# A change to a kernel

A Trainium2 kernel in raw Bass. Each change is traced through the code before it is run; then its result is given, and at the end why.

## The inputs

From the reference program:

~~~python
D_MODEL = 2048
BATCH = 1
SEQ = 256
DEPTH = 1
PLE_DIM = 256
ATTN_WIDTH = D_MODEL // 2
CONV_WIDTH = D_MODEL - ATTN_WIDTH
HEAD_DIM = 64
N_Q_HEADS = ATTN_WIDTH // HEAD_DIM
N_KV_HEADS = 4
GQA_GROUP = N_Q_HEADS // N_KV_HEADS
KV_WIDTH = N_KV_HEADS * HEAD_DIM
WINDOW = 128
BLOCK = 128
ROT_DIM = HEAD_DIM // 4
ROPE_THETA = 500000.0
CONV_K = 3
CONV_GROUPS = 16
EPS = 1e-6
NEG_INF = -1e30
SEG_WIDTHS = (ATTN_WIDTH, KV_WIDTH, KV_WIDTH, ATTN_WIDTH,
              CONV_WIDTH, CONV_WIDTH, CONV_WIDTH, CONV_WIDTH)
IN_WIDTH = sum(SEG_WIDTHS)
SPLITS = [int(v) for v in np.cumsum(SEG_WIDTHS)[:-1]]
RNN_WIDTH = D_MODEL
RNN_BLOCKS = 16
CONV_WIDTH_2 = 4
RG_C = 8.0
N_HEADS = 16
HEAD_DIM_2 = D_MODEL // N_HEADS
KV_RANK = 512
IDX_HEADS = 16
IDX_DIM = 64
TOPK_MAX = 256
Q_BLOCK = 128
PEER_HEADS = 8
PEER_KEYS = 128
PEER_EXPERTS = PEER_KEYS * PEER_KEYS
PEER_QDIM = 256
PEER_TOPK = 16
PEER_CHUNK = 128
IN_WIDTH_2 = sum(SPLITS_2)
_drawn_inputs = setup_inputs
def setup_inputs(seed=0):
    out = dict(first_inputs(seed))
    for name, value in second_inputs(seed + 1).items():
        if name != "x":
            out[name + "_2"] = value
    return out
def setup_inputs(seed=0):
    import zlib
    import numpy as np
    out = dict(_drawn_inputs(seed))
    spreads = {}
    factors = {'q_norm_gain': 8.0,
     'k_norm_gain': 7.057,
     'attn_sinks': 53.744,
     'ple_gate_norm_gain': 4.661,
     'b_ple_gate': 6.616,
     'ple_norm_gain': 2.919,
     'rg_ba_2': 19.215,
     'rg_bx_2': 11.25,
     'kv_norm_g_2': 3.786,
     'idx_ln_g_2': 2.86,
     'idx_ln_b_2': 4.422,
     'conv_b_2': 3.045,
     'norm_ffn_g_2': 3.527}
    for name, (base, spread) in spreads.items():
        noise = np.random.default_rng([zlib.crc32(name.encode()), seed]).standard_normal(out[name].shape)
        drawn = base * np.exp(spread * noise) if base else spread * noise
        out[name] = __import__('jax').numpy.asarray(drawn.astype(out[name].dtype))
    for name, factor in factors.items():
        out[name] = (out[name] * factor).astype(out[name].dtype)
    return out
~~~

## The kernel

This version passes the check below. Parts that the changes do not touch are left out, as marked.

~~~python
from contextlib import ExitStack, contextmanager
import numpy as np
import concourse.bass as bass
from concourse import mybir
F32 = mybir.dt.float32
F32R = mybir.dt.float32r
U32 = mybir.dt.uint32
ALU = mybir.AluOpType
ACT = mybir.ActivationFunctionType
X_AXIS = mybir.AxisListType.X
P = 128
S = 256
TT = S // P
D = 2048
KT = D // P
# ... lines 16 to 18 left out
NEG = -1e30
TAKEN = -3e38
QH, KVH, HD = 16, 4, 64
GROUP = QH // KVH
ATTN_W = QH * HD
KV_W = KVH * HD
QKVG_W = 2 * ATTN_W + 2 * KV_W
CONV_J = (D - ATTN_W) // P
# ... lines 27 to 72 left out
class Steps:
# ... lines 74 to 78 left out
    def wait(self):
        self.eng.wait_ge(self.sem, self.offset + self.n)
    @contextmanager
    def turns(self, i, per, count):
        base = self.n
        self.offset = i * per
        yield
        assert self.n - base == per, (self.n - base, per)
        self.offset = 0
        self.n = base + per * count
def build(nc, stream, x, p_t, rows, consts, params, rg_w, ukv, keys_t, out):
    ctx = ExitStack()
    with ctx:
# ... lines 92 to 99 left out
        act_hi = act2[:, :, 0, :]
        act_lo = act2[:, :, 1, :]
# ... lines 102 to 124 left out
        banks = [ctx.enter_context(nc.psum_tensor(f"bank{i}", [P, 512], F32)) for i in range(8)]
# ... lines 126 to 129 left out
        def c(name):
            return cst[:, CONST[name][0]:CONST[name][1]]
        def pa(name):
            return par[:, PARAM[name][0]:PARAM[name][1]]
        ident = c("ident")
# ... lines 135 to 138 left out
        ZT = at(12288, TT * QKVG_W).rearrange("p (t n) -> p t n", t=TT)
        ple_row = at(12288, D)
        gate_row = at(12288, D)
        MIXT = at(17408, KT * S).rearrange("p (k n) -> p k n", k=KT)
# ... lines 143 to 147 left out
        YM = at(26880, TT * ATTN_W).rearrange("p (t n) -> p t n", t=TT)
        SC = at(28928, GROUP * 2 * P)
        ET = at(29952, GROUP * 2 * P)
# ... lines 151 to 153 left out
        CC = at(31488, S)
        CU = at(31744, S + 4)
        CY = at(32004, S)
        CG = at(32260, S)
        CS = at(8192, S)
        CH = at(8448, S)
        CB = at(8704, S)
# ... lines 161 to 234 left out
        esum = stat[:, 76:80]
        esink = stat[:, 80:84]
        rec = stat[:, 84:88]
# ... lines 238 to 277 left out
        act_hi_ready = sem("act_hi_ready")
        act_lo_ready = sem("act_lo_ready")
# ... lines 280 to 290 left out
        conv_gate = sem("conv_gate")
        conv_gate_used = sem("conv_gate_used")
        low_ready = sem("low_ready")
        summed = sem("summed")
        conv_h_used = sem("conv_h_used")
        conv_b_used = sem("conv_b_used")
# ... lines 297 to 300 left out
        exps = sem("exps")
        probs_turned = sem("probs_turned")
        probs_kept = sem("probs_kept")
        mixed = sem("mixed")
        mix_used = sem("mix_used")
        ym_turned = sem("ym_turned")
# ... lines 307 to 388 left out
        def split_hi(act, pair, half, odd, first=False, units=(0, 1)):
            for u in units:
# ... lines 391 to 394 left out
                act.activation(w_hi[:, s, :], raw[:, s, :], ACT.Copy).then_inc(hi_ready, 1)
        def split_lo(dve, pair, half, odd, first=False, units=(0, 1)):
            for u in units:
# ... lines 398 to 401 left out
                dve.tensor_tensor(w_lo[:, s, :], raw[:, s, :], w_hi[:, s, :].bitcast(F32),
                                  ALU.subtract).then_inc(lo_ready, 1)
        def ahead(split, eng, part, i, per, k, units=(0, 1)):
            base = FIRST[part] + k + 2
            split(eng, i * per + base, i * (per // 2) + base // 2, base % 2, units=units)
        def pair_of(part, i, per, k):
            return i * per + (FIRST[part] + k)
        def columns_out(pe, pair, odd, out_ap, units=(0, 1), fills=None):
            for u in units:
                if fills and u == 1:
                    pe.wait_ge(act_lo_ready, fills * KT)
                s = unit_slot(odd, u)
                pe.wait_ge(lo_ready, 2 * pair + u + 1)
                for kk in range(8):
                    k = 8 * u + kk
                    hi = w_hi[:, s, kk * P:(kk + 1) * P]
                    lo = w_lo[:, s, kk * P:(kk + 1) * P]
                    pe.matmul(out_ap, hi, act_hi[:, k, :], start=(k == 0), stop=False)
# ... lines 420 to 425 stand in the diff
            for u in units:
                if fills and u == 1:
                    pe.wait_ge(act_lo_ready, fills * KT)
                s = unit_slot(odd, u)
                pe.wait_ge(hi_ready, 2 * pair + u + 1)
                for kk in range(8):
                    k = 8 * u + kk
                    pe.matmul(bank[:, :], w_hi[:, s, kk * P:(kk + 1) * P],
                              act2[:, k, :, :].rearrange("p a n -> p (a n)"), start=(k == 0), stop=False)
                if u and between:
                    between()
                pe.wait_ge(lo_ready, 2 * pair + u + 1)
                for kk in range(8):
                    k = 8 * u + kk
                    mm = pe.matmul(bank[:, 0:S], w_lo[:, s, kk * P:(kk + 1) * P], act_hi[:, k, :], start=False,
                                   stop=(k == KT - 1))
                mm.then_inc(unit_done, 1)
        def low_half(act, dest, bank):
            act.activation(dest, bank[:, S:2 * S], ACT.Copy).then_inc(low_ready, 1)
        def add_halves(dve, dest, bank, block):
            dve.wait_ge(low_ready, block + 1)
            dve.tensor_tensor(dest, dest, bank[:, 0:S], ALU.add).then_inc(summed, 1)
        def wait_summed(eng, block):
            eng.wait_ge(summed, block + (SUMMED_AT_START + 1))
        def tokens_out(pe, part, i, per, k0, outs, fills, acts=None, units=range(8)):
            high, low = acts or (act_hi, act_lo)
            for uu in units:
                if uu == 4 and fills:
                    pe.wait_ge(act_lo_ready, fills * KT)
                pair = pair_of(part, i, per, k0 + uu // 2)
                s = unit_slot((FIRST[part] + k0 + uu // 2) % 2, uu % 2)
                pe.wait_ge(lo_ready, 2 * pair + uu % 2 + 1)
                for kk in range(2):
                    k = 2 * uu + kk
                    hi = w_hi[:, s, kk * 512:(kk + 1) * 512]
                    lo = w_lo[:, s, kk * 512:(kk + 1) * 512]
                    for t in range(TT):
                        a_hi = high[:, k, t * P:(t + 1) * P]
                        a_lo = low[:, k, t * P:(t + 1) * P]
                        pe.matmul(outs[t], a_hi, hi, start=(k == 0), stop=False)
                        pe.matmul(outs[t], a_hi, lo, start=False, stop=False)
                        mm = pe.matmul(outs[t], a_lo, hi, start=False, stop=(k == KT - 1))
                mm.then_inc(unit_done, 1)
        primed = [y_made, z_saved, early_ready, scored, rg_done, logits_made, hot2, hot_used, conv_b_used,
                  conv_h_used, conv_gate_used, qi_scored, rel_used, xc_ready, th_used, gr_used, head_mixed, ps_made,
                  ps_used, act_ready, qkvg_taken_s, qkvg_taken_v, probs_kept, mix_used, added, gated, rel_ready,
# ... lines 472 to 474 left out
        def _(sp):
# ... lines 476 to 487 left out
            with sp.Fori(1, UNITS // SLOTS) as q:
# ... lines 489 to 504 left out
        def _(pool):
# ... lines 506 to 512 left out
            with pool.Fori(0, TT) as t:
                with pool.Fori(0, KVH) as g:
                    u = t * KVH + g
# ... lines 516 to 520 left out
            with pool.Fori(0, KT) as j:
                wait_summed(pool, block_of("rnn", j, 2, 0))
# ... lines 523 to 527 left out
            wait_summed(pool, block_of("rnn", KT - 1, 2, 1))
            with pool.Fori(0, H2) as h:
                pool.wait_ge(logits_made, h + 1)
                pool.tensor_copy(QS2, QT2[:, bass.ds(h, 1), :].rearrange("p o n -> p (o n)")).then_inc(q_staged, 1)
                for n in range(2):
                    wait_summed(pool, block_of("heads", h, 2, n))
# ... lines 534 to 560 left out
        def _(act):
# ... lines 562 to 576 left out
            def keep_hi(n, gain):
                for k in range(KT):
                    act.wait_ge(turned, n * KT + k + 1)
                    act.activation(act_hi[:, k, :], banks[k % 8][:, 0:S], ACT.Copy, scale=gain[:, k:k + 1])\
                       .then_inc(act_hi_ready, 1)
            def keep_hi_tiles(n, gain, high, b):
                for pair in range(2):
                    act.wait_ge(turned, n * KT + 4 * b + 2 * pair + 2)
                    for kk in range(2):
                        k = 4 * b + 2 * pair + kk
                        act.activation(high[:, k, :], banks[4 + 2 * (b % 2) + pair][:, kk * S:(kk + 1) * S], ACT.Copy,
                                       scale=gain[:, k:k + 1]).then_inc(act_hi_ready, 1)
            act.wait_ge(pt_ready, 16)
            act.activation(act_hi[:, 0:2, :], PT.rearrange("p (k n) -> p k n", k=2), ACT.Copy).then_inc(ple_taken, 1)
# ... lines 591 to 593 left out
            for cb in range(4):
                act.wait_ge(unit_done, cb + 1)
                act.activation(E[:, 0, cb * 512:(cb + 1) * 512], banks[2 * cb][:, :], ACT.Copy).then_inc(ple_taken, 1)
            ahead(split_hi, act, "ple", 0, 2, 0)
            act.wait_ge(const_ready, 32)
            keep_hi(0, pa("norm_gain"))
# ... lines 600 to 603 left out
            def take_qkvg(c_, i, per, k0, n):
# ... lines 605 to 608 left out
                act.activation(ZT[:, 0, bass.ds(c_ * 512, 512)], banks[2 * n][:, :], ACT.Copy)\
# ... lines 610 to 616 left out
            for t in range(TT):
                act.activation(XN[:, t, 0:1280], ZT[:, t, 0:1280], ACT.Square).then_inc(qk_squares, 1)
# ... lines 619 to 623 left out
            for k in range(8):
                act.activation(QT[:, k, :], banks[4 + k // 2][:, (k % 2) * S:(k % 2 + 1) * S], ACT.Copy).then_inc(qk_kept, 1)
# ... lines 626 to 628 left out
            act.activation(YM, ZT[:, :, 1536:2560], ACT.Tanh, scale=0.5).then_inc(silu_tanh, 1)
            with act.Fori(0, CONV_J) as j:
                ahead(split_hi, act, "conv", j, 4, 0)
                act.wait_ge(unit_done, 2 * pair_of("conv", j, 4, 0) + 2)
                act.wait_ge(conv_b_used, j + 1)
                low_half(act, CS, banks[0])
                wait_summed(act, block_of("conv", j, 4, 0))
                act.activation(CG, CS, ACT.Tanh, scale=0.5).then_inc(conv_gate, 1)
                act.wait_ge(sc_max, j + 1)
                for h in range(GROUP):
                    act.activation(SC[:, h * S:(h + 1) * S], SC[:, h * S:(h + 1) * S], ACT.Exp,
                                   bias=nm[:, h:h + 1], accum_out=esum[:, h:h + 1]).then_inc(exps, 1)
                act.activation(esink, dsink, ACT.Exp).then_inc(exps, 1)
                ahead(split_hi, act, "conv", j, 4, 1)
                act.wait_ge(unit_done, 2 * pair_of("conv", j, 4, 1) + 2)
                act.wait_ge(conv_h_used, j + 1)
                low_half(act, CC, banks[1])
                ahead(split_hi, act, "conv", j, 4, 2)
                act.wait_ge(unit_done, 2 * pair_of("conv", j, 4, 2) + 2)
                low_half(act, CH, banks[2])
                act.wait_ge(probs_turned, j + 1)
                act.activation(ET[:, 0:512], banks[6][:, :], ACT.Copy).then_inc(probs_kept, 1)
                act.activation(ET[:, 512:1024], banks[7][:, :], ACT.Copy).then_inc(probs_kept, 1)
                ahead(split_hi, act, "conv", j, 4, 3)
# ... lines 653 to 660 stand in the diff
                for t in range(TT):
                    cols = slice(b * 512, (b + 1) * 512)
                    act.activation(XN[:, t, cols], X[:, t, cols], ACT.Square,
                                   accum_out=ss4[:, 4 * t + b:4 * t + b + 1]).then_inc(squares, 1)
            def root_of_sums(i):
                act.wait_ge(mean_ready, i + 1)
                act.activation(std, ss, ACT.Sqrt).then_inc(std_ready, 1)
            def split_and_square(part, base, i):
                for k in range(16):
                    if k == 15 and part == "w_o":
                        warm_root()
                        block_squares(added, base, 3)
                        root_of_sums(i)
                    ahead(split_hi, act, part, 0, 8, k)
                    if part == "w_out" and k == 6:
                        act.wait_ge(softplus_ready, 1)
                        act.activation(sp_b, sp_a, ACT.Exp, scale=-1.0).then_inc(softplus_ready, 1)
                    if k >= 4 and k % 4 == 1:
                        if part == "w_out":
                            keep_hi_tiles(1, pa("gate_gain"), gate_in_hi, k // 4 - 1)
                        block_squares(added, base, k // 4 - 1)
            act.dma_start(gate_row, rows[1, :, :]).then_inc(row_ready, 16)
            split_and_square("w_out", 0, 2)
            warm_root()
            block_squares(added, 0, 3)
            for b in range(4):
                for k in range(4):
# ... lines 688 to 692 left out
                    if k == 1 and not b:
                        keep_hi_tiles(1, pa("gate_gain"), gate_in_hi, 3)
                        root_of_sums(2)
                    elif k == 1:
                        keep_hi_tiles(2, pa("mix_gain"), act_hi, b - 1)
# ... lines 698 to 700 left out
            for k in range(4):
                ahead(split_hi, act, "ckv", 0, 4, k)
                if k == 1:
                    keep_hi_tiles(2, pa("mix_gain"), act_hi, 3)
# ... lines 705 to 708 left out
            for t in range(TT):
                act.activation(CKV[:, t, :], banks[t][:, :], ACT.Copy, scale=rstd[:, t:t + 1]).then_inc(ckv_kept, 1)
            act.wait_ge(unit_done, 2 * pair_of("kiwi", 0, 2, 0) + 2)
            act.activation(KWT, banks[2][:, 0:S], ACT.Copy).then_inc(kwt_kept, 1)
            ahead(split_hi, act, "kiwi", 0, 2, 0)
            act.wait_ge(kw_turned, 1)
            for t in range(TT):
                act.activation(KW[:, t, 0:80], banks[3][:, t * P:t * P + 80], ACT.Copy, scale=rstd[:, t:t + 1])\
# ... lines 717 to 724 left out
            def index_queries(i, n):
# ... lines 726 to 729 left out
                act.activation(QIS[:, n % 2, :], banks[n % 2][:, 0:S], ACT.Copy).then_inc(qi_kept, 1)
# ... lines 731 to 741 left out
            act.activation(RSTD_ROW, banks[5][:, 0:S], ACT.Copy).then_inc(row_kept, 1)
            act.wait_ge(ki_turned, 1)
            act.activation(KIT, banks[2][:, 0:S], ACT.Copy).then_inc(ki_kept, 1)
            for k in range(RT):
                act.wait_ge(ckv_turned, 2 * (k // 2) + 2)
                act.activation(CKVT[:, k, :], banks[6 + k // 2][:, (k % 2) * S:(k % 2 + 1) * S], ACT.Copy,
                               scale=pa("kv_gain")[:, k:k + 1]).then_inc(ckvt_kept, 1)
            act.dma_start(UKV, ukv[0:1, :, :].rearrange("o p (k n) -> p (o k) n", n=P)).then_inc(ukv_ready, 16)
            with act.Fori(0, IH // 4 - 1) as i:
# ... lines 751 to 754 left out
            ahead(split_hi, act, "rnn", 0, 2, 0, units=(0,))
# ... lines 756 to 788 left out
            def head(h, first=False, last=False):
                act.wait_ge(k_made, h + 1)
                act.wait_ge(logits_made, h + 1)
                act.activation(KTS, banks[2][:, 0:S], ACT.Copy).then_inc(k_kept, 1)
# ... lines 793 to 804 left out
                for t in range(TT):
                    act.activation(LG[:, t, :], LG[:, t, :], ACT.Exp, bias=nm[:, t:t + 1],
                                   accum_out=esum[:, t:t + 1]).then_inc(p_exp, 1)
# ... lines 808 to 817 left out
                act.activation(PTS, banks[5][:, :], ACT.Copy).then_inc(p_kept, 1)
# ... lines 819 to 826 left out
            def copy_halves(dest, bank, pair, block, before):
                act.wait_ge(unit_done, 2 * pair + 2)
                act.wait_ge(pool_summed, block + (5 - before))
                act.activation(dest, bank[:, :], ACT.Copy).then_inc(copied, 1)
# ... lines 831 to 839 left out
            def router_turn(h, first=False):
                def keep_query(a):
                    copy_halves(QUERY_HALVES[:, a, :], banks[a], pair_of("wqu", h, 4, a), h * 4 + a, 4)
                def keep_scores(a):
                    act.wait_ge(ps_made[a], h + 2)
                    act.wait_ge(ps_used[a], h + 1)
                    act.activation(PS[:, a, :, :].rearrange("p t n -> p (t n)"), banks[4 + a][:, 0:S],
                                   ACT.Copy).then_inc(ps_kept[a], 1)
# ... lines 848 to 874 left out
            def save_decoded(i, n):
                wait_summed(act, block_of("u_decode", i, 2, n))
# ... lines 877 to 887 left out
            for a in range(3):
                act.wait_ge(picks_turned, 2 * a + 2)
                act.activation([first_index, second_index, gate_lo][a], banks[4 + a][:, 0:S], ACT.Copy).then_inc(slots_kept, 1)
            act.wait_ge(slots_kept, 3)
            act.activation(gate_hi.bitcast(F32R), gate_lo, ACT.Copy).then_inc(slots_kept, 1)
# ... lines 893 to 895 left out
            def save_gelu(i, n):
                wait_summed(act, block_of("u_gates", i, 2, n))
# ... lines 898 to 901 left out
            def gates_turn(i, first=False):
                for n in range(2):
# ... lines 904 to 906 left out
                    for half in range(2):
                        act.wait_ge(hot_used[2 * half + 1], i * 2 + n + 2)
                        act.activation(G[:, :, bass.ds(i * 8 + (4 * n + 2 * half), 2)],
                                       GATE_BANKS[n][half].rearrange("p (t a b) -> p a b t", t=2, a=2)[:, 1, :, :],
                                       ACT.Copy).then_inc(gate_low, 1)
# ... lines 912 to 921 left out
            def late_turn(i):
                for n in range(2):
# ... lines 924 to 930 left out
                    wait_summed(act, block_of("u_late", i, 2, n))
                    act.activation(GZ[:, n, :], GZ[:, n, :], ACT.Gelu).then_inc(gelu_ready[n], 1)
            def expert_hi(b, n, done):
                act.wait_ge(unit_done, done)
                act.activation(expert_hi_t[:, n, :], G[:, bass.ds(b, 1), :].rearrange("p o n -> p (o n)"), ACT.Copy)                   .then_inc(eh_ready, 1)
# ... lines 936 to 998 left out
        def _(dve):
# ... lines 1000 to 1004 left out
            def keep_lo(i, gain):
                for k in range(KT):
                    dve.wait_ge(act_hi_ready, i * KT + k + 1)
                    dve.scalar_tensor_tensor(out=act_lo[:, k, :], in0=banks[k % 8][:, 0:S], scalar=gain[:, k:k + 1],
                                             in1=act_hi[:, k, :].bitcast(F32), op0=ALU.mult, op1=ALU.subtract)\
                       .then_inc(act_lo_ready, 1)
            def root(i, sum_ap, n, std_ap, rstd_ap, squares_, mean_, std_sem, need):
# ... lines 1012 to 1014 left out
                dve.reciprocal(rstd_ap, std_ap).then_inc(rstd_ready, 1)
                dve.wait_ge(rstd_ready, i + 1 + i // 4)
            def keep_lo_tiles(i, gain, high, low, b):
                for pair in range(2):
                    dve.wait_ge(act_hi_ready, i * KT + 4 * b + 2 * pair + 2)
                    for kk in range(2):
                        k = 4 * b + 2 * pair + kk
                        dve.scalar_tensor_tensor(out=low[:, k, :],
                                                 in0=banks[4 + 2 * (b % 2) + pair][:, kk * S:(kk + 1) * S],
                                                 scalar=gain[:, k:k + 1], in1=high[:, k, :].bitcast(F32),
                                                 op0=ALU.mult, op1=ALU.subtract).then_inc(act_lo_ready, 1)
# ... lines 1026 to 1033 left out
            dve.tensor_tensor(act_lo[:, 0:2, :], PT.rearrange("p (k n) -> p k n", k=2),
                              act_hi[:, 0:2, :].bitcast(F32), ALU.subtract).then_inc(ple_done, 1)
            split_lo(dve, 0, 0, 0, first=True)
            split_lo(dve, 1, 0, 1, first=True)
# ... lines 1038 to 1048 left out
            ahead(split_lo, dve, "ple", 0, 2, 0)
            dve.wait_ge(const_ready, 32)
            keep_lo(0, pa("norm_gain"))
            ahead(split_lo, dve, "ple", 0, 2, 1)
# ... lines 1053 to 1055 left out
            for t in range(TT):
                ins = dve.scalar_tensor_tensor(out=E[:, t, :], in0=E[:, t, :], scalar=rstd[:, t:t + 1], in1=ple_row,
                                               op0=ALU.mult, op1=ALU.mult)
                if t == 0:
                    ahead(split_lo, dve, "qkvg", 0, 8, 0)
            ins.then_inc(e_normed, 1)
            def take_qkvg(c_, i, per, k0, n):
                for k in range(0 if c_ else 1, 4):
                    ahead(split_lo, dve, "qkvg", i, per, k0 + k)
                dve.wait_ge(unit_done, 2 * pair_of("qkvg", i, per, k0 + 3) + 2)
                dve.tensor_copy(ZT[:, 1, bass.ds(c_ * 512, 512)], banks[2 * n + 1][:, :])\
# ... lines 1067 to 1074 left out
            def more():
                ahead(split_lo, dve, "qkvg", 0, 8, next(lows))
            heads = QH + KVH
            step(dve.tensor_scalar(nsink, pa("sinks"), -1.0, None, ALU.mult))
            for t in range(TT):
                step(dve.tensor_copy(VP[:, 1 + t, :], ZT[:, t, 1280:1536]))
            dve.wait_ge(qk_squares, 2)
            for t in range(TT):
                step(dve.tensor_reduce(ss40[:, t * heads:(t + 1) * heads],
                                       XN[:, t, 0:1280].rearrange("p (h d) -> p h d", d=HD), X_AXIS, ALU.add))
            step.wait()
            dve.tensor_scalar(ss40, ss40, 1.0 / HD, EPS, ALU.mult, ALU.add).then_inc(qk_mean, 1)
            dve.wait_ge(qk_std, 1)
            step(dve.reciprocal(ss40, ss40))
            more()
            step.wait()
            zqk = [ZT[:, t, 0:1280].rearrange("p (h d) -> p h d", d=HD) for t in range(TT)]
            for t in range(TT):
                step(dve.tensor_tensor(zqk[t], zqk[t], ss40[:, t * heads:(t + 1) * heads].unsqueeze(2)
                                       .broadcast_to([P, heads, HD]), ALU.mult))
            more()
            step.wait()
            for t in range(TT):
                step(dve.tensor_tensor(zqk[t][:, 0:QH, :], zqk[t][:, 0:QH, :],
                                       pa("q_gain").unsqueeze(1).broadcast_to([P, QH, HD]), ALU.mult))
                step(dve.tensor_tensor(zqk[t][:, QH:heads, :], zqk[t][:, QH:heads, :],
                                       pa("k_gain").unsqueeze(1).broadcast_to([P, KVH, HD]), ALU.mult))
# ... lines 1102 to 1104 left out
            for t in range(TT):
                x1, x2 = zqk[t][:, :, 0:HALF], zqk[t][:, :, HALF:ROT]
                cos = c("cos")[:, t * HALF:(t + 1) * HALF].unsqueeze(1).broadcast_to([P, heads, HALF])
                sin = c("sin")[:, t * HALF:(t + 1) * HALF].unsqueeze(1).broadcast_to([P, heads, HALF])
# ... lines 1109 to 1113 left out
                step(dve.tensor_tensor(x1, rot[0], rot[1], ALU.subtract))
                step(dve.tensor_tensor(x2, rot[2], rot[3], ALU.add))
                step.wait()
            kd = KD.rearrange("p (t g r d) -> p t g r d", t=TT, g=KVH, r=2)
# ... lines 1118 to 1121 left out
            def keep_block(b, n):
                dve.wait_ge(unit_done, 2 * pair_of("qkvg", 0, 8, 4 * b + 3) + 2)
                dve.tensor_copy(ZT[:, 1, b * 512:(b + 1) * 512], banks[2 * n + 1][:, :]).then_inc(qkvg_taken_v[n], 1)
            more()
            keep_block(3, 1)
            for _ in range(4):
                more()
            keep_block(4, 0)
            dve.wait_ge(qk_turned, 24)
            for g in range(KVH):
                dve.tensor_copy(KTP[:, g, P:3 * P], banks[2 + g // 2][:, (g % 2) * S:(g % 2 + 1) * S])\
                   .then_inc(qk_kept, 1)
            dve.wait_ge(silu_tanh, 1)
            for t in range(TT):
# ... lines 1136 to 1142 stand in the diff
                        out=SC[:, b * 512:(b + 1) * 512].rearrange("p (h n) -> p h n", h=2),
                        in0=banks[4 + b][:, :].rearrange("p (h n) -> p h n", h=2), scalar=HD ** -0.5,
                        in1=band_t.unsqueeze(1).broadcast_to([P, 2, S]), op0=ALU.mult, op1=ALU.add))
                step.wait()
                step(dve.tensor_reduce(mx, SC.rearrange("p (h n) -> p h n", h=GROUP), X_AXIS, ALU.max))
                step.wait()
                step(dve.scalar_tensor_tensor(out=nm, in0=mx, scalar=-1.0, in1=nsink[:, bass.ds(g * GROUP, GROUP)],
# ... lines 1150 to 1207 stand in the diff
            def softplus():
                lam = pa("lam")
                step(dve.tensor_scalar(sp_c, lam, -1.0, None, ALU.mult))
                step.wait()
                dve.tensor_tensor(sp_a, lam, sp_c, ALU.max).then_inc(softplus_ready, 1)
                step(dve.tensor_scalar(nba, pa("ba"), -1.0, None, ALU.mult))
                step(dve.tensor_scalar(hbx, pa("bx"), 0.5, None, ALU.mult))
                dve.wait_ge(softplus_ready, 2)
                step(dve.tensor_scalar(sp_c, sp_b, 2.0, None, ALU.add))
                step.wait()
                step(dve.reciprocal(sp_c, sp_c))
                step.wait()
                step(dve.tensor_tensor(sp_b, sp_b, sp_c, ALU.mult))
# ... lines 1221 to 1237 left out
            def add_blocks(part, first_banks=(0, 2)):
                for b in range(4):
                    n = b % 2
                    for k in range(3):
                        ahead(split_lo, dve, part, 0, 8, 4 * b + k)
                        if part == "w_out" and b and k == 1:
                            keep_lo_tiles(2, pa("gate_gain"), gate_in_hi, gate_in_lo, b - 1)
                        if part == "w_out" and (b, k) == (1, 2):
# ... lines 1246 to 1250 left out
                    if b < 3 or part == "w_out":
                        ahead(split_lo, dve, part, 0, 8, 4 * b + 3)
            add_blocks("w_out")
# ... lines 1254 to 1256 left out
            for b in range(4):
                n = b % 2
                for k in range(3):
                    ahead(split_lo, dve, "gate", 0, 8, 4 * b + k)
                    if k == 1 and not b:
                        keep_lo_tiles(2, pa("gate_gain"), gate_in_hi, gate_in_lo, 3)
                        norm_rows(2)
                    elif k == 1:
                        keep_lo_tiles(3, pa("mix_gain"), act_hi, act_lo, b - 1)
# ... lines 1266 to 1270 left out
                ahead(split_lo, dve, "gate", 0, 8, 4 * b + 3)
# ... lines 1272 to 1283 left out
            for k in range(4):
                ahead(split_lo, dve, "ckv", 0, 4, k)
                if k == 1:
                    keep_lo_tiles(3, pa("mix_gain"), act_hi, act_lo, 3)
# ... lines 1288 to 1290 left out
                    for t in range(TT):
                        step(dve.tensor_scalar(RSTD_DIAG[:, t, :], ident, rstd[:, t:t + 1], None, ALU.mult))
                    step.wait()
                    dve.sem_inc(rstd_ready, 1)
            for k in range(2):
                ahead(split_lo, dve, "kiwi", 0, 2, k)
# ... lines 1297 to 1303 left out
            step(dve.tensor_tensor(kc, ki, mx[:, 0:2].unsqueeze(2).broadcast_to([P, TT, ID]), ALU.subtract))
# ... lines 1305 to 1358 left out
            def rnn_gates(j):
# ... lines 1360 to 1362 left out
                dve.reciprocal(RI[:, 0:S], RI[:, 0:S]).then_inc(r_ready, 1)
# ... lines 1364 to 1415 left out
            def finish_head(h):
# ... lines 1417 to 1428 left out
                dve.scalar_tensor_tensor(out=low, in0=YH, scalar=0.5, in1=high.bitcast(F32), op0=ALU.mult,
                                         op1=ALU.subtract).then_inc(head_mixed, 1)
# ... lines 1431 to 1609 left out
            def expert_lo(b, n, need):
                dve.wait_ge(eh_ready, need)
                dve.tensor_tensor(expert_lo_t[:, n, :], G[:, bass.ds(b, 1), :].rearrange("p o n -> p (o n)"),
                                  expert_hi_t[:, n, :].bitcast(F32), ALU.subtract).then_inc(el_ready, 1)
# ... lines 1614 to 1650 left out
            def final_reciprocal(t):
                dve.wait_ge(fin_std, t + 1)
                dve.reciprocal(rstd[:, t:t + 1], std[:, t:t + 1]).then_inc(fin_rstd, 1)
# ... lines 1654 to 1676 left out
        def _(pe):
            def turn_rows(n, fill):
                for k in range(KT):
                    if k % 4 == 0:
                        pe.wait_ge(normed, 4 * n + k // 4 + 1)
                    if k >= 8:
                        pe.wait_ge(act_lo_ready, fill * KT + k - 7)
                    for t in range(TT):
                        ins = pe.transpose(banks[k % 8][:, t * P:(t + 1) * P], XN[:, t, k * P:(k + 1) * P], ident)
                    ins.then_inc(turned, 1)
                pe.wait_ge(act_lo_ready, fill * KT + 10)
            def turn_block(turn, b, taken):
                pe.wait_ge(taken[b % 2], b // 2 * 2 + 3)
                if 4 * turn + b >= 2:
                    pe.wait_ge(act_lo_ready, 2 * KT + 4 * (4 * turn + b - 1))
                for k in range(4 * b, 4 * b + 4):
                    for t in range(TT):
                        off = (k % 2) * S + t * P
                        ins = pe.transpose(banks[4 + 2 * (b % 2) + k % 4 // 2][:, off:off + P],
                                           X[:, t, k * P:(k + 1) * P], ident)
                    ins.then_inc(turned, 1)
            pe.wait_ge(ple_done, 1)
            for cb in range(4):
                pe.wait_ge(lo_ready, cb + 1)
                for kk in range(2):
                    hi = w_hi[:, cb, kk * 512:(kk + 1) * 512]
                    lo = w_lo[:, cb, kk * 512:(kk + 1) * 512]
                    for t in range(TT):
                        o = banks[2 * cb + t][:, :]
                        a_hi = act_hi[:, kk, t * P:(t + 1) * P]
                        a_lo = act_lo[:, kk, t * P:(t + 1) * P]
# ... lines 1708 to 1714 left out
            with pe.Fori(0, 2) as i:
                for n in range(2):
                    pe.wait_ge(qkvg_taken_s[n], i + 1)
                    pe.wait_ge(qkvg_taken_v[n], i + 1)
                    tokens_out(pe, "qkvg", i, 8, 4 * n, [banks[2 * n][:, :], banks[2 * n + 1][:, :]], 1)
            pe.wait_ge(qkvg_taken_s[0], 3)
            pe.wait_ge(qkvg_taken_v[0], 3)
            tokens_out(pe, "qkvg", 0, 8, 16, [banks[0][:, :], banks[1][:, :]], 1)
            pe.wait_ge(qk_ready, 1)
            for k in range(8):
                for t in range(TT):
                    pe.transpose(banks[4 + k // 2][:, (k % 2) * S + t * P:(k % 2) * S + (t + 1) * P],
                                 ZT[:, t, k * P:(k + 1) * P], ident).then_inc(qk_turned, 1)
            pe.wait_ge(qkvg_taken_s[1], 3)
            pe.wait_ge(qkvg_taken_v[1], 3)
            for g in range(KVH):
                for t in range(TT):
                    off = (t * KVH + g) * P
                    pe.transpose(banks[2 + g // 2][:, (g % 2) * S + t * P:(g % 2) * S + (t + 1) * P],
                                 KD[:, off:off + P], ident).then_inc(qk_turned, 1)
            def conv_pair(j, n):
                wait_summed(pe, block_of("conv", j, 4, n - 4))
                halves_out(pe, pair_of("conv", j, 4, n), n % 2, banks[n])
# ... lines 1738 to 1740 left out
            with pe.Fori(0, TT) as t:
                with pe.Fori(0, KVH) as g:
                    j = t * KVH + g
                    conv_pair(j, 0)
                    pe.wait_ge(staged, j * 2 + 2)
                    pe.wait_ge(mix_used, j + 1)
                    pe.wait_ge(qk_kept, 12)
                    for h in range(GROUP):
                        lo = (h % 2) * HD
                        ins = pe.matmul(banks[4 + h % 2][:, (h // 2) * S:(h // 2 + 1) * S],
                                        QST[lo:lo + HD, h // 2, :], KST[lo:lo + HD, :], start=True, stop=True)
# ... lines 1752 to 1754 left out
                    pe.wait_ge(exps, j * 5 + 4)
                    pe.wait_ge(probs_kept, j * 2 + 1)
                    for kb in range(2):
                        for h in range(GROUP):
                            ins = pe.transpose(banks[6 + kb][:, h * P:(h + 1) * P],
                                               SC[:, h * S + kb * P:h * S + (kb + 1) * P], ident)
                    ins.then_inc(probs_turned, 1)
                    conv_pair(j, 3)
                    pe.wait_ge(probs_kept, j * 2 + 3)
                    for h in range(GROUP):
                        for kb in range(2):
                            ins = pe.matmul(banks[4][:, order[h] * HD:(order[h] + 1) * HD],
                                            ET[:, kb * 512 + h * P:kb * 512 + (h + 1) * P],
# ... lines 1768 to 1780 stand in the diff
                        pe.wait_ge(taken[n], i * 2 + base + 1)
                        tokens_out(pe, part, i, 8, 4 * n, [banks[2 * n][:, :], banks[2 * n + 1][:, :]], fills)
# ... lines 1783 to 1789 stand in the diff
                tokens_out(pe, "w_out", 0, 8, 4 * b, outs, 0, units=range(4, 8))
            pe.wait_ge(act_lo_ready, 2 * KT + 12)
            for b in range(4):
                outs = [banks[2 * (b % 2)][:, :], banks[2 * (b % 2) + 1][:, :]]
                acts = (gate_in_hi, gate_in_lo)
                pe.wait_ge(gated[b % 2], b // 2 * 2 + 1)
                if b < 2:
                    pe.wait_ge(added[b % 2], 5)
                tokens_out(pe, "gate", 0, 8, 4 * b, outs, 0, acts, range(4))
                if b:
                    turn_block(1, b - 1, gated)
                else:
                    turn_block(0, 3, added)
                tokens_out(pe, "gate", 0, 8, 4 * b, outs, 0, acts, range(4, 6))
                pe.wait_ge(act_lo_ready, 3 * KT)
                tokens_out(pe, "gate", 0, 8, 4 * b, outs, 0, acts, range(6, 8))
            outs = [banks[0][:, :], banks[1][:, :]]
            pe.wait_ge(gated[0], 5)
            pe.wait_ge(act_lo_ready, 3 * KT + 12)
            tokens_out(pe, "ckv", 0, 4, 0, outs, 0, units=range(4))
            turn_block(1, 3, gated)
            tokens_out(pe, "ckv", 0, 4, 0, outs, 0, units=range(4, 6))
            pe.wait_ge(act_lo_ready, 4 * KT)
            tokens_out(pe, "ckv", 0, 4, 0, outs, 0, units=range(6, 8))
            pe.wait_ge(gated[1], 5)
            columns_out(pe, pair_of("kiwi", 0, 2, 0), 0, banks[2][:, 0:S])
            for u in range(2):
                pe.wait_ge(lo_ready, 2 * pair_of("kiwi", 0, 2, 1) + u + 1)
                pe.matmul(banks[7][:, 0:2], w_hi[:, 2 + u, 0:P], act_hi[:, 0, 0:2], start=True, stop=True)\
# ... lines 1819 to 1828 left out
            def index_queries(i, n, units=(0, 1)):
                columns_out(pe, pair_of("qi", i, 2, n), n % 2, banks[n % 2][:, 0:S], units=units)
            pe.wait_ge(ckv_kept, 2)
            index_queries(0, 0, units=(0,))
            pe.wait_ge(kwt_kept, 1)
            for t in range(TT):
                ins = pe.transpose(banks[3][:, t * P:(t + 1) * P], KWT[:, t * P:(t + 1) * P], ident)
# ... lines 1836 to 1840 left out
            index_queries(0, 0, units=(1,))
            index_queries(0, 1)
            pe.wait_ge(ki_ready, 1)
            for t in range(TT):
                ins = pe.transpose(banks[2][:, t * P:(t + 1) * P], KID[:, t, :], ident)
            ins.then_inc(ki_turned, 1)
            pe.wait_ge(ckv_normed, 2)
            for k in range(RT):
                for t in range(TT):
                    ins = pe.transpose(banks[6 + k // 2][:, (k % 2) * S + t * P:(k % 2) * S + (t + 1) * P],
                                       CKV[:, t, k * P:(k + 1) * P], ident)
# ... lines 1852 to 1854 left out
            with pe.Fori(0, IH // 4 - 1) as i:
# ... lines 1856 to 1866 left out
            def rnn_inputs(j):
                wait_summed(pe, block_of("rnn", j, 2, 0 - 2))
                halves_out(pe, pair_of("rnn", j, 2, 0), 0, banks[0])
            def rnn_queries(j):
                wait_summed(pe, block_of("rnn", j, 2, 1 - 2))
# ... lines 1872 to 1907 left out
            def one_head(h, first=False, last=False):
                wait_summed(pe, block_of("heads", h, 2, 0 - 2))
# ... lines 1910 to 1919 left out
                wait_summed(pe, block_of("heads", h, 2, 1 - 2))
# ... lines 1921 to 1946 left out
            wait_summed(pe, block_of("heads", H2 - 1, 2, 1))
# ... lines 1948 to 1968 left out
            def decode_turn(i):
                for n in range(2):
                    wait_summed(pe, block_of("u_decode", i, 2, n - 2))
# ... lines 1972 to 1976 left out
            for a in range(3):
                pe.wait_ge(picks_ready, a + 1)
                for t in range(TT):
                    pe.transpose(banks[4 + a][:, t * P:(t + 1) * P],
                                 PICKT[:, a, t, :, :].rearrange("p h k -> p (h k)"),
                                 ident).then_inc(picks_turned, 1)
# ... lines 1983 to 1995 left out
            with pe.Fori(0, LATE // 2) as i:
                for n in range(2):
                    wait_summed(pe, block_of("u_late", i, 2, n - 2))
                    halves_out(pe, pair_of("u_late", i, 2, n), n, banks[2 + n])
            def expert(i, n, first=False):
# ... lines 2001 to 2004 left out
                for u in range(2):
                    if first and u == 1:
                        wait_summed(pe, block_of("u_late", LATE // 2 - 1, 2, 1))
# ... lines 2008 to 2084 left out
def _constants():
# ... lines 2086 to 2089 left out
    band = [np.where(inside & (j >= P), 0, NEG), np.where(inside, 0, NEG)]
# ... lines 2091 to 2096 left out
def _parameters(i):
# ... lines 2098 to 2100 left out
    cw = i["conv_w"][0].reshape(3, CONV_J, P).transpose(2, 1, 0).reshape(P, -1)
# ... lines 2102 to 2134 left out
~~~

## The check

Each version is built for the chip and then run in the instruction-level simulator with its race detector on. The run must end, and the outputs must be finite and agree with the reference within bounds. A version can fail by a data race, a semaphore race, a deadlock, NaN or inf, wrong values, a read of memory that it has not written, or a refusal by the build. The simulator fills memory that was never written with NaN and refuses most reads of bytes that still belong to an earlier tile.

## Change 1, to the kernel above

~~~diff
--- before.py
+++ after.py
@@ -420,6 +420,8 @@
                     pe.matmul(out_ap, hi, act_lo[:, k, :], start=False, stop=False)
                     mm = pe.matmul(out_ap, lo, act_hi[:, k, :], start=False, stop=(k == KT - 1))
                 mm.then_inc(unit_done, 1)
+        def ym_chunk(k):
+            return banks[(0, 1, 2, 5, 6, 7, 4, 4)[k]][:, (k == 7) * S:(k == 7) * S + S]
         def block_of(part, i, per, k):
             return i * per + (HALVED[part] + k)
         def halves_out(pe, pair, odd, bank, units=(0, 1), between=None, fills=None):
@@ -653,8 +655,9 @@
                 act.wait_ge(unit_done, 2 * pair_of("conv", j, 4, 3) + 2)
                 low_half(act, CB, banks[3])
             for k in range(8):
-                act.wait_ge(ym_turned, k + 1)
-                act.activation(act_hi[:, k, :], banks[k][:, 0:S], ACT.Copy).then_inc(act_hi_ready, 1)
+                act.wait_ge(ym_turned, k + 1 if k < 6 else 8)
+                act.activation(act_hi[:, k, :], ym_chunk(k), ACT.Copy).then_inc(act_hi_ready, 1)
+            act.wait_ge(conv_b_used, CONV_J + 1)
             act.activation(act_hi[:, 8:16, :], MIXT[:, 8:16, :], ACT.Copy).then_inc(act_hi_ready, 8)
             def block_squares(taken, base, b):
                 act.wait_ge(taken[b % 2], base + b // 2 * 2 + 3)
@@ -1136,7 +1139,8 @@
                 step(dve.scalar_tensor_tensor(out=ZT[:, t, 1536:2560], in0=YM[:, t, :], scalar=1.0,
                                               in1=ZT[:, t, 1536:2560], op0=ALU.add, op1=ALU.mult))
             step.wait()
-            def att_scores(u, g):
+            def att_scores(t, u, g):
+                band_t = c("band")[:, t * S:(t + 1) * S]
                 dve.wait_ge(scored, u + 2)
                 for b in range(2):
                     step(dve.scalar_tensor_tensor(
@@ -1150,58 +1154,71 @@
                                               op0=ALU.mult, op1=ALU.min))
                 step.wait()
                 dve.tensor_tensor(dsink, nm, nsink[:, bass.ds(g * GROUP, GROUP)], ALU.subtract).then_inc(sc_max, 1)
+            def conv_front(t, j, g):
+                cw = pa("conv_w")
+                ahead(split_lo, dve, "conv", j, 4, 0)
+                add_halves(dve, CS, banks[0], block_of("conv", j, 4, 0))
+                att_scores(t, j, g)
+                dve.wait_ge(conv_gate, j + 1)
+                dve.scalar_tensor_tensor(out=CG, in0=CG, scalar=1.0, in1=CS, op0=ALU.add,
+                                         op1=ALU.mult).then_inc(conv_gate_used, 1)
+                dve.wait_ge(exps, j * 5 + 5)
+                step(dve.tensor_tensor(rec, esum, esink, ALU.add))
+                step.wait()
+                step(dve.reciprocal(rec, rec))
+                ahead(split_lo, dve, "conv", j, 4, 1)
+                ahead(split_lo, dve, "conv", j, 4, 2)
+                add_halves(dve, CC, banks[1], block_of("conv", j, 4, 1))
+                add_halves(dve, CH, banks[2], block_of("conv", j, 4, 2))
+                wait_summed(dve, block_of("conv", j, 4, 2))
+                dve.tensor_tensor(CU[:, 2:2 + S], CC, CH, ALU.mult).then_inc(conv_h_used, 1)
+                dve.wait_ge(conv_h_used, j + 2)
+                step(dve.tensor_scalar(CY, CU[:, 0:S], cw[:, bass.ds(j * 3, 1)], None, ALU.mult))
+                step.wait()
+                for tap in range(1, 3):
+                    step(dve.scalar_tensor_tensor(out=CY, in0=CU[:, tap:tap + S],
+                                                  scalar=cw[:, bass.ds(j * 3 + tap, 1)], in1=CY,
+                                                  op0=ALU.mult, op1=ALU.add))
+                    step.wait()
+            def conv_tail(j):
+                add_halves(dve, CB, banks[3], block_of("conv", j, 4, 3))
+                wait_summed(dve, block_of("conv", j, 4, 3))
+                step(dve.tensor_tensor(CY, CY, CB, ALU.mult))
+                step.wait()
+                dve.wait_ge(conv_gate_used, j + 2)
+                dve.scalar_tensor_tensor(out=MIXT[:, bass.ds(j + 8, 1), :].rearrange("p o n -> p (o n)"),
+                                         in0=CY, scalar=0.5, in1=CG, op0=ALU.mult, op1=ALU.mult)\
+                   .then_inc(conv_b_used, 1)
+            def mix_out(t, j, g):
+                dve.wait_ge(mixed, j + 1)
+                step(dve.tensor_tensor(ET[:, 0:S].rearrange("p (b a d) -> p b a d", b=2, a=2),
+                                       banks[4][:, 0:S].rearrange("p (b a d) -> p b a d", b=2, a=2),
+                                       rec.rearrange("p (a b) -> p b a", a=2).unsqueeze(3)
+                                       .broadcast_to([P, 2, 2, HD]), ALU.mult))
+                step.wait()
+                dve.scalar_tensor_tensor(out=YM[:, t, bass.ds(g * S, S)], in0=ET[:, 0:S], scalar=0.5,
+                                         in1=ZT[:, t, bass.ds(g * S + 1536, S)], op0=ALU.mult,
+                                         op1=ALU.mult).then_inc(mix_used, 1)
             for t in range(TT):
-                band_t = c("band")[:, t * S:(t + 1) * S]
-                with dve.Fori(0, KVH) as g:
+                with dve.Fori(0, KVH - t // (TT - 1)) as g:
                     j = g + t * KVH
-                    with step.turns(g, 11, KVH):
-                        cw = pa("conv_w")
-                        ahead(split_lo, dve, "conv", j, 4, 0)
-                        add_halves(dve, CS, banks[0], block_of("conv", j, 4, 0))
-                        att_scores(j, g)
-                        dve.wait_ge(conv_gate, j + 1)
-                        dve.scalar_tensor_tensor(out=CG, in0=CG, scalar=1.0, in1=CS, op0=ALU.add,
-                                                 op1=ALU.mult).then_inc(conv_gate_used, 1)
-                        dve.wait_ge(exps, j * 5 + 5)
-                        step(dve.tensor_tensor(rec, esum, esink, ALU.add))
-                        step.wait()
-                        step(dve.reciprocal(rec, rec))
-                        ahead(split_lo, dve, "conv", j, 4, 1)
-                        ahead(split_lo, dve, "conv", j, 4, 2)
-                        add_halves(dve, CC, banks[1], block_of("conv", j, 4, 1))
-                        add_halves(dve, CH, banks[2], block_of("conv", j, 4, 2))
-                        wait_summed(dve, block_of("conv", j, 4, 2))
-                        dve.tensor_tensor(CU[:, 2:2 + S], CC, CH, ALU.mult).then_inc(conv_h_used, 1)
-                        dve.wait_ge(conv_h_used, j + 2)
-                        step(dve.tensor_scalar(CY, CU[:, 0:S], cw[:, bass.ds(j * 3, 1)], None, ALU.mult))
-                        step.wait()
-                        for tap in range(1, 3):
-                            step(dve.scalar_tensor_tensor(out=CY, in0=CU[:, tap:tap + S],
-                                                          scalar=cw[:, bass.ds(j * 3 + tap, 1)], in1=CY,
-                                                          op0=ALU.mult, op1=ALU.add))
-                            step.wait()
+                    with step.turns(g, 11, KVH - t // (TT - 1)):
+                        conv_front(t, j, g)
                         ahead(split_lo, dve, "conv", j, 4, 3)
-                        add_halves(dve, CB, banks[3], block_of("conv", j, 4, 3))
-                        wait_summed(dve, block_of("conv", j, 4, 3))
-                        step(dve.tensor_tensor(CY, CY, CB, ALU.mult))
-                        step.wait()
-                        dve.wait_ge(conv_gate_used, j + 2)
-                        dve.scalar_tensor_tensor(out=MIXT[:, bass.ds(j + 8, 1), :].rearrange("p o n -> p (o n)"),
-                                                 in0=CY, scalar=0.5, in1=CG, op0=ALU.mult, op1=ALU.mult)\
-                           .then_inc(conv_b_used, 1)
-                        dve.wait_ge(mixed, j + 1)
-                        step(dve.tensor_tensor(ET[:, 0:S].rearrange("p (b a d) -> p b a d", b=2, a=2),
-                                               banks[4][:, 0:S].rearrange("p (b a d) -> p b a d", b=2, a=2),
-                                               rec.rearrange("p (a b) -> p b a", a=2).unsqueeze(3)
-                                               .broadcast_to([P, 2, 2, HD]), ALU.mult))
-                        step.wait()
-                        dve.scalar_tensor_tensor(out=YM[:, t, bass.ds(g * S, S)], in0=ET[:, 0:S], scalar=0.5,
-                                                 in1=ZT[:, t, bass.ds(g * S + 1536, S)], op0=ALU.mult,
-                                                 op1=ALU.mult).then_inc(mix_used, 1)
-            for k in range(8):
-                dve.wait_ge(act_hi_ready, KT + k + 1)
-                dve.tensor_tensor(act_lo[:, k, :], banks[k][:, 0:S], act_hi[:, k, :].bitcast(F32), ALU.subtract)\
-                   .then_inc(act_lo_ready, 1)
+                        conv_tail(j)
+                        mix_out(t, j, g)
+            def ym_lo(chunks):
+                for k in chunks:
+                    dve.wait_ge(act_hi_ready, KT + k + 1)
+                    dve.tensor_tensor(act_lo[:, k, :], ym_chunk(k), act_hi[:, k, :].bitcast(F32), ALU.subtract)\
+                       .then_inc(act_lo_ready, 1)
+            conv_front(TT - 1, CONV_J - 1, KVH - 1)
+            ahead(split_lo, dve, "conv", CONV_J - 1, 4, 3, units=(0,))
+            mix_out(TT - 1, CONV_J - 1, KVH - 1)
+            ym_lo(range(4))
+            conv_tail(CONV_J - 1)
+            ym_lo(range(4, 8))
+            ahead(split_lo, dve, "conv", CONV_J - 1, 4, 3, units=(1,))
             dve.wait_ge(act_hi_ready, 2 * KT)
             dve.tensor_tensor(act_lo[:, 8:16, :], MIXT[:, 8:16, :], act_hi[:, 8:16, :].bitcast(F32), ALU.subtract)\
                .then_inc(act_lo_ready, 8)
@@ -1768,13 +1785,12 @@
                                             VP[:, bass.ds(t + kb, 1), bass.ds(g * HD, HD)]
                                             .rearrange("p o n -> p (o n)"), start=(kb == 0), stop=(kb == 1))
                     ins.then_inc(mixed, 1)
-            pe.wait_ge(mix_used, CONV_J + 1)
-            pe.wait_ge(conv_b_used, CONV_J + 1)
+            wait_summed(pe, block_of("conv", CONV_J - 1, 4, 2))
             for k in range(8):
+                pe.wait_ge(mix_used, CONV_J if k < 6 else CONV_J + 1)
                 for t in range(TT):
-                    ins = pe.transpose(banks[k][:, t * P:(t + 1) * P], YM[:, t, k * P:(k + 1) * P], ident)
+                    ins = pe.transpose(ym_chunk(k)[:, t * P:(t + 1) * P], YM[:, t, k * P:(k + 1) * P], ident)
                 ins.then_inc(ym_turned, 1)
-            pe.wait_ge(act_lo_ready, KT + 8)
             def blocks_out(part, taken, base, fills):
                 with pe.Fori(0, 2) as i:
                     for n in range(2):
@@ -1783,7 +1799,10 @@
             for b in range(4):
                 outs = [banks[2 * (b % 2)][:, :], banks[2 * (b % 2) + 1][:, :]]
                 pe.wait_ge(added[b % 2], b // 2 * 2 + 1)
-                tokens_out(pe, "w_out", 0, 8, 4 * b, outs, 0, units=range(4))
+                for uu in range(4):
+                    if not b:
+                        pe.wait_ge(act_lo_ready, KT + 2 * uu + 2)
+                    tokens_out(pe, "w_out", 0, 8, 4 * b, outs, 0, units=(uu,))
                 if b:
                     turn_block(0, b - 1, added)
                 pe.wait_ge(act_lo_ready, 2 * KT)
~~~

### Trace

1. Hunks in order.
- `ym_chunk(k)`: chunks 0..5 go to banks 0,1,2,5,6,7; chunks 6 and 7 go to bank 4, columns 0:256 and 256:512. Bank 3 is avoided.
- ACT: reads `ym_chunk(k)`; waits `ym_turned` k+1, or 8 for k≥6; new wait `conv_b_used` ≥ 9 before the MIXT copy.
- DVE: `att_scores` takes t; the loop body splits into `conv_front`, `conv_tail`, `mix_out`; the t=1 loop runs 3 trips; trip j=7 is peeled and reordered with `ym_lo`; the last `split_lo` is cut into unit 0 and unit 1.
- PE: waits `mix_used` ≥ 9 and `conv_b_used` ≥ 9 are replaced by `wait_summed` on conv block (7,2) and `mix_used` 8 or 9 per chunk; `act_lo_ready` ≥ KT+8 is removed.
- PE w_out, b=0: per-unit waits `act_lo_ready` ≥ 18, 20, 22, 24.

2. Counts. CONV_J = 1024/128 = 8. `mix_used` and `conv_b_used` are in `primed`; the old wait CONV_J+1 = 9 fits one prime plus eight trips. So `mix_used` ≥ 8 means `mix_out` of j=0..6 is complete, ≥ 9 includes j=7. `KVH - t // (TT - 1)` gives 4 for t=0 and 3 for t=1. Steps per trip: `att_scores` 2+1+1 = 4, rec 2, taps 1+2 = 3, `conv_tail` 1, `mix_out` 1: 11, matching `step.turns(g, 11, ...)`. After the loop `self.n = base + 11*3`, and the peeled trip counts on with offset 0.

3. YM contents for the early transposes. Chunk k reads `YM[:, t, k*128:(k+1)*128]`, so g = k//2. Chunks 0..5 need g=0..2 for both t, that is j=0,1,2,4,5,6, all inside `mix_used` ≥ 8. Chunks 6,7 need j=3 and j=7 and wait for 9. The YM reads are covered.

4. Banks 0,1,2 as transpose targets. Their last readers are `low_half` on ACT and `add_halves` on DVE for blocks (7,0), (7,1), (7,2). `add_halves` waits `low_ready` block+1 before incrementing `summed`, so PE's `wait_summed(pe, block_of("conv", 7, 4, 2))` covers all six reads.

5. Bank 5 (chunk 3). It holds scores for j=7, read by DVE in `att_scores`, which is followed by `step.wait()` and then `sc_max`. ACT waits `sc_max` j+1 before its exps; PE waited `exps` ≥ 7*5+4 = 39 inside trip 7. The read ended before PE left the loop.

6. Banks 6,7 (chunks 4,5). ACT copies them to ET, two increments of `probs_kept` per trip, one prime. PE waits `probs_kept` ≥ j*2+3 = 17 = 1+16 in trip 7, so both copies are finished.

7. Bank 4 (chunks 6,7). DVE's `mix_out(7)` reads `banks[4][:, 0:S]`, then `step.wait()`, then increments `mix_used` to 9; PE waits 9 at k=6. Can ACT read chunk 6 while PE writes chunk 7 in the same bank? The Trainium skill, page "PSUM — Partial Sum Buffer", says two engines collide in one bank and quadrant even at disjoint columns. ACT waits `ym_turned` ≥ 8 for k=6, after both transposes, which closes that pair.

8. ACT against DVE in bank 4. ACT at k=6 copies columns 0:256 and increments `act_hi_ready` to KT+7 = 23. ACT at k=7 passes `ym_turned` ≥ 8 at once and reads columns 256:512. DVE `ym_lo` at k=6 waits only `act_hi_ready` ≥ 23 and reads columns 0:256 of bank 4. Is anything ordering DVE's k=6 read against ACT's k=7 read? No wait for 24 stands before it; 24 is first required at k=7. The same page states that a ScalarE read and a VectorE read on one bank and quadrant collide, disjoint columns included. In the old code each k had its own bank, so DVE's read of bank k never shared a bank with ACT's read of k+1. The kernel's own `keep_lo_tiles` waits `... + 2 * pair + 2`, both halves of a shared bank, before reading either; `ym_lo` lacks that. Something between chunks 3 and 4 on DVE might still delay it: `conv_tail(7)` runs `add_halves` with `low_ready` for block (7,3), which ACT issues before its chunk loop, so it says nothing about k=7. The two reads of bank 4 on all 128 partitions are unordered: a PSUM bank conflict.

9. Deadlock over the split `split_lo`. `ahead` with base+2 prepares the pair two ahead: conv (7,3) prepares the second pair of w_out. ACT performs `ahead(split_hi, act, "conv", j, 4, 3)` before `low_half(act, CB, banks[3])`. `conv_pair(7, 3)` needs the low split issued under k=1 in `conv_front`, which comes earlier. `mix_out(7)` needs `mixed` 8, which PE gives after `conv_pair(7,3)` and `probs_kept` 17, all independent of later DVE work. `ym_lo(range(4))` needs ACT past `low_half` on bank 3 and PE transposes 0..3, which need `summed` (7,2) from `conv_front` and `mix_used` 8. ACT's wait `conv_b_used` 9 comes after its eight copies, and `conv_tail(7)` does not depend on it. The w_out unit uu=3 needs the deferred unit-1 split, which DVE issues after `ym_lo(4..8)`, itself free of w_out. The waits inside `split_hi`/`split_lo` are left out. No cycle shows in the printed lines.

10. The deferred split changes `lo_ready` order? Unit 0 then unit 1, no other split in between, so counts keep their meaning.

11. MIXT. Previously ACT's read of `MIXT[:, 8:16, :]` was covered through PE's `conv_b_used` wait and `ym_turned`. The new `act.wait_ge(conv_b_used, CONV_J + 1)` restores it. DVE's read follows `act_hi_ready` ≥ 32.

12. `act_hi[:, k]` and `act_lo[:, k]` overwrites. The conv matmuls of pair (7,3) read them; ACT waits `unit_done` for that pair before `low_half` on bank 3 and so before any chunk copy, and DVE follows ACT.

13. w_out writes into banks 0,1. At uu=0 PE waits `act_lo_ready` ≥ 18: DVE has read chunks 0 and 1, each after ACT's read, so banks 0 and 1 are free and k=0,1 operands exist. uu=1..3 wait 20, 22, 24 for k up to 7. For b=1, bank 2 is covered by 24. Bank 3: its DVE reader `add_halves` in `conv_tail(7)` is waited by `wait_summed(dve, ...)` before `ym_lo(4..8)`, so `act_lo_ready` ≥ 22 implies it. `turn_block(0, 0)` writes banks 4,5 after 24 was seen.

14. `mix_out(7)` before `conv_tail(7)`: ET, rec and YM are disjoint from CY, CB, CG; `rec`'s reciprocal is covered by later `step.wait()` calls in `conv_front`.

15. Forecast. Every write-read pair closes on a printed wait, and no deadlock appears. One fault stands: step 8, DVE's chunk-6 read and ACT's chunk-7 read of bank 4 have no ordering on any schedule. Both are reads, and whether the detector reports read against read is not settled by the printed lines; the check counts a bank conflict as a data race, and the skill counts this pair as a collision. The expected failure is a data race in bank 4.

Verdict before the run: it fails with a data race (chance of passing: 30 in 100).

### Result

The version failed with a data race.

~~~text
PsumBankConflict: PSUM bank conflict (core 0): DVE READ(bank4) and the earlier Activation READ(bank4) both use PSUM bank 4, partitions 0-31, and nothing orders them: the earlier instruction is Activation instruction #261 and engine DVE is only synchronized with Activation instructions through #260.
Prior Instruction I-738 : ACT Activation wait:S[ym_turned]>=8 out=[dt.float32r@act2_set+3584:[[8192, 128], [1, 256]]] in=[dt.float32@bank4_set+256:[[512, 128], [1, 256]], 0, 1, 0] func=ActivationFunctionType.Copy  update:S[act_hi_ready]++1
Current Instruction I-3457 : DVE TensorTensor wait:S[act_hi_ready]>=23 out=[dt.float32r@act2_set+3328:[[8192, 128], [1, 256]]] in=[dt.float32@bank4_set:[[512, 128], [1, 256]], dt.float32@act2_set+3072:[[8192, 128], [1, 256]]] op=AluOpType.subtract  update:S[act_lo_ready]++1
~~~

## Trying a fix

Step 8 found this fault. Activation instruction #261 is `ACT`'s chunk-7 read of bank 4, columns 256:512; the DVE instruction is `ym_lo` at k=6. Its wait for 23 vouches only through #260. A repair must make k=6 wait for 24.

~~~diff
--- before.py
+++ after.py
@@ -1210,5 +1210,5 @@
             def ym_lo(chunks):
                 for k in chunks:
-                    dve.wait_ge(act_hi_ready, KT + k + 1)
+                    dve.wait_ge(act_hi_ready, KT + (k + 1 if k < 6 else 8))
                     dve.tensor_tensor(act_lo[:, k, :], ym_chunk(k), act_hi[:, k, :].bitcast(F32), ALU.subtract)\
                        .then_inc(act_lo_ready, 1)
~~~

With 24 required at k=6, both of `ACT`'s bank 4 reads are complete before either DVE read. `ACT` reaches 24 on `ym_turned` 8 alone, which needs `mix_used` 9 from the earlier `mix_out`, so no cycle arises. Chunks 0 to 5 keep their own banks and counts. The remaining risk is a second fault in the reordered last trip, for instance around the deferred unit-1 split, whose inner waits are not printed. Chance of passing: 86 in 100.

The patched version passed the check.

The run confirms the cure in the simulator (not run on a chip): the race is gone and no deadlock or second fault appeared. The wait for 24 is one repair, not the only one as "must" has it: by the printed code `ACT`'s k=7 copy could instead wait for DVE's k=6 subtraction, `act_lo_ready` at KT + 7 (not run). PE's waits are unchanged: w_out unit 3 already asks for `act_lo_ready` KT + 8, which needs both chunks. The forecast's risk about `split_hi` and `split_lo` rested on left-out lines and did not show.

## Why change 1 failed

The deciding rule is from the Trainium skill, page "PSUM — Partial Sum Buffer": two engines on one bank and quadrant collide, read against read and disjoint columns included. Before the change, `KT + k + 1` was enough because chunk k had `banks[k]` to itself. By that page a chip is harmed too when the reads overlap: `PSUM_COLLISION`, status 1004, mostly wrong read data (not run on a chip).

The trace in hindsight. Step 8 decided it. The result settles step 15's doubt: the detector reports read against read in one bank. Step 15 went too far in "Every write-read pair closes on a printed wait": the weight slots that the deferred split reads and writes rest on waits in left-out lines. Step 9 rested on the left-out waits of `split_hi` and `split_lo`; step 2 inferred a prime of one from the old wait `CONV_J + 1`.

To carry over. When a change packs two chunks into one PSUM bank that two engines access, check that each access by one engine is ordered, in either direction, against every access by the other in that bank and quadrant, not only against the access to the same chunk. Reads at disjoint columns of one bank and quadrant need ordering too.
